# A change to a kernel

A Trainium2 kernel in raw Bass. Each change is traced through the code before it is run; then its result is given, and at the end why.

## The inputs

From the reference program:

~~~python
D_MODEL = 2048
BATCH = 1
SEQ = 256
DEPTH = 1
H_A = 8
DQK_A = 128
DV_A = 256
D_A = H_A * DV_A
QK_A = H_A * DQK_A
CHUNK = 64
CONV_K = 4
H_B = 16
D_NOPE = 128
D_ROPE = 64
D_HQK = D_NOPE + D_ROPE
D_VB = 128
D_B = H_B * D_VB
Q_LORA = 512
KV_LORA = 512
Q_BLOCK = 128
ROPE_THETA = 10000.0
EPS = 1e-6
NEG_INF = -1e30
SPLIT_SIZES = (QK_A, QK_A, D_A, D_A, H_A, H_A, D_A, Q_LORA, KV_LORA, D_ROPE, D_B, D_MODEL, D_MODEL)
N_IN = sum(SPLIT_SIZES)
MIX_WIDTH = D_MODEL
FOURIER_WIDTH = MIX_WIDTH // 2
N_FOURIER_GROUPS = 4
FOURIER_GROUP_DIM = FOURIER_WIDTH // N_FOURIER_GROUPS
ATTN_WIDTH = MIX_WIDTH - FOURIER_WIDTH
HEAD_DIM = 128
N_HEADS = ATTN_WIDTH // HEAD_DIM
WINDOW_DILATIONS = ((128, 1), (512, 4), (2048, 16))
D_FF = 4 * D_MODEL
IN_WIDTH = FOURIER_WIDTH + 3 * ATTN_WIDTH
RMS_EPS = 1e-6
_drawn_inputs = setup_inputs
def setup_inputs(seed=0):
    out = dict(first_inputs(seed))
    for name, value in second_inputs(seed + 1).items():
        if name != "x":
            out[name + "_2"] = value
    return out
def setup_inputs(seed=0):
    import zlib
    import numpy as np
    out = dict(_drawn_inputs(seed))
    spreads = {}
    factors = {'norm_g': 6.729,
     'mlstm_norm_g': 31.607,
     'q_lat_g': 8.0,
     'kv_lat_g': 8.0,
     'q_norm_g': 8.0,
     'k_norm_g': 8.0,
     'norm_mix_g_2': 19.491,
     'norm_mlp_g_2': 19.856,
     'norm_final_g_2': 7.493}
    for name, (base, spread) in spreads.items():
        noise = np.random.default_rng([zlib.crc32(name.encode()), seed]).standard_normal(out[name].shape)
        drawn = base * np.exp(spread * noise) if base else spread * noise
        out[name] = __import__('jax').numpy.asarray(drawn.astype(out[name].dtype))
    for name, factor in factors.items():
        out[name] = (out[name] * factor).astype(out[name].dtype)
    return out
~~~

## The kernel

This version passes the check below. Parts that the changes do not touch are left out, as marked.

~~~python
import concourse.bass as bass
from concourse import mybir
from contextlib import ExitStack, contextmanager
import numpy as np
P = 128
TOK, TT = 256, 2
D = 2048
KT = D // P
CW = 512
H_A, DK_A, DV_A = 8, 128, 256
H_B, D_NOPE, D_ROPE, D_HQK = 16, 128, 64, 192
H_2, HD_2 = 8, 128
# ... lines 13 to 18 left out
PIECE = 2 * CW
RING = 4
# ... lines 21 to 23 left out
UP_W = 256
UP_CHUNKS = D // UP_W
UNITS = 1 + 4 * (4 + 4 + 8 + 4 + 2 + 8) + 14 + 4 * (4 + 4 + 4) + 4 * 8 + 4 * 4 + 4 * N_SLABS * 8
STEPS = 8
SUM_AT = (1, 2, 3)
PAIRS = 2 * N_SLABS - 1
END_ORDER = (2, 3, 0, 1)
# ... lines 31 to 45 stand in the diff
        first.append(len(where))
        if u in SUM_UNITS:
            where += [(u, 0, PIECE, False), (u, PIECE, CW, False), (u, 0, PIECE, True), (u, PIECE, PIECE, True)]
        else:
            where += [(u, 0, PIECE, False), (u, PIECE, PIECE, False)]
    return where, first
WHERE, FIRST_PIECE = _pieces()
PIECES = len(WHERE)
DEEP = FIRST_PIECE[UNITS_MLP]
# ... lines 55 to 65 left out
    at = 0
# ... lines 67 to 84 left out
    for g, at in enumerate(((8, 0), (9, 0), (13, 0), (13, 1), (14, 0), (14, 1), (14, 3), (14, 4))):
# ... lines 86 to 91 left out
        self.n, self.reg, self.step = 0, None, 0
    def add(self, k=1):
        self.n += k
    def at(self, ahead=0):
        v = self.n + ahead
        return v if self.reg is None else self.reg * self.step + v
# ... lines 98 to 110 left out
def build(nc, stream, x_in, consts_in, early_in, params_in, pos_in, dft_in, alibi_in, fg_in, wf_in, z_store, ga_store, gb_store,
# ... lines 112 to 114 left out
    MUL, ADD, SUB, MAX, MIN = ALU.mult, ALU.add, ALU.subtract, ALU.max, ALU.min
    ctx = ExitStack()
    with ctx:
        base = 16512
        K = 1024
        def place(name, shape, dt, kb):
            return nc.alloc_sbuf_tensor_at(name, shape, dt, offset=base + int(kb * K))
        raw = place("raw", [P, RING, 2 * PIECE], f32, 0)
        w_hi = place("w_hi", [P, RING, PIECE], f32r, 32)
        w_lo = place("w_lo", [P, RING, PIECE], f32r, 48)
        a_both = place("a_both", [P, KT, 2, TOK], f32r, 64)
        a_hi, a_lo = a_both[:, :, 0, :], a_both[:, :, 1, :]
        nat = place("nat", [P, TT, D], f32, 96)
# ... lines 128 to 135 left out
        kn_t = place("kn_t", [P, H_B, TOK], f32, 128)
        yb = place("yb", [P, TT, D], f32, 144.25)
        qr_t = place("qr_t", [P, H_B // 2, TOK], f32, 160.25)
        kr_t = place("kr_t", [P, H_B // 2, TOK], f32, 168.25)
        v_b = place("v_b", [P, TT, D], f32, 176.25)
# ... lines 141 to 148 stand in the diff
        gb = place("gb", [P, TT, D], f32, 128)
        x_of = {"r0": place("x_r0", [P, TT, CW], f32, 64), "r1": place("x_r1", [P, TT, CW], f32, 72),
                "k0": place("x_k0", [P, TT, CW], f32, 80), "k2": place("x_k2", [P, TT, CW], f32, 76),
                "q0": place("x_q0", [P, TT, CW], f32, 72), "q1": place("x_q1", [P, TT, CW], f32, 76),
                "q2": place("x_q2", [P, TT, CW], f32, 92), "q3": place("x_q3", [P, TT, CW], f32, 88)}
        roped_of = [place("roped0", [P, TT, CW], f32, 68), place("roped1", [P, TT, CW], f32, 76)]
        shared_of = [place(f"shared{m}", [P, TT, 4 * D_ROPE], f32, kb) for m, kb in enumerate((84, 86, 84, 86))]
# ... lines 156 to 173 left out
        w_hi_end = place("w_hi_end", [P, RING, PIECE], f32r, 64)
        w_lo_end = place("w_lo_end", [P, RING, PIECE], f32r, 80)
        w_hi_deep = place("w_hi_deep", [P, 2, PIECE], f32r, 144.25)
        w_lo_deep = place("w_lo_deep", [P, 2, PIECE], f32r, 152.25)
# ... lines 178 to 180 left out
        w_sum = place("w_sum", [P, 2, 2 * PIECE], f32, 162.25 + 4 * len(SUM_AT))
# ... lines 182 to 193 left out
        at = 192.25
        cst = place("cst", [P, N_CONSTS], f32, at)
        at += N_CONSTS * 4 / K
        par = place("par", [P, N_PARAMS], f32, at)
        at += N_PARAMS * 4 / K
        at = -(-at * K // 32) * 32 / K
# ... lines 200 to 205 stand in the diff
        def little(name, shape, dt=f32):
            nonlocal at
            n = 1
            for s in shape[1:]:
                n *= s
# ... lines 211 to 227 left out
        inv1 = little("inv1", [P, TT])
# ... lines 229 to 258 left out
        tbank = [psum(f"tbank{i}") for i in range(2)]
        bank_a = psum("bank_a")
        bank_b = psum("bank_b")
        parts = (tbank + [bank_a, bank_b], proj)
        parts_in = ([bank_a, bank_b] + tbank, proj)
# ... lines 264 to 272 stand in the diff
        def sem(name):
            return ctx.enter_context(nc.semaphore(name))
        raw_landed = [sem(f"raw_landed{i}") for i in range(RING)]
        w_rounded = sem("w_rounded")
        w_rest = sem("w_rest")
        w_used = sem("w_used")
        proj_read = sem("proj_read")
# ... lines 280 to 290 left out
        dve_seq = sem("dve_seq")
# ... lines 292 to 311 left out
        qk_ready = sem("qk_ready")
        sig = sem("sig")
        gated = sem("gated")
# ... lines 315 to 355 left out
        tile_done = sem("tile_done")
        w_summed = sem("w_summed")
        ms_summed = sem("ms_summed")
        ms_rounded = sem("ms_rounded")
        ms_rest = sem("ms_rest")
# ... lines 361 to 367 stand in the diff
        GATED_IN = 2 + 8 + 8
        def wait(eng, s, value):
            if not isinstance(value, int) or value > 0:
                eng.wait_ge(s, value)
# ... lines 372 to 375 left out
        def _(sp):
            ident_cols = CONSTS["ident"]
            sp.dma_start(cst[:, ident_cols], consts_in[:, ident_cols]).then_inc(ident_ready, 16)
            for c in range(4):
# ... lines 380 to 382 left out
                sp.dma_start(nat[:, :, cols], x_v[:, :, cols]).then_inc(x_ready[c], 16)
# ... lines 384 to 388 left out
            for u in range(RING, UNITS):
                sp.wait_ge(w_rest, FIRST_PIECE[u - RING] + 2)
                sp.dma_start(raw[:, u % RING, :], stream[u]).then_inc(raw_landed[u % RING], 16)
            sp.wait_ge(out_ready, 2)
            sp.dma_start(out_v[:, 0, :], nat[:, 0, :]).then_inc(stored, 16)
            for n, c in ((3, 3), (4, 0)):
                cols = slice(c * CW, (c + 1) * CW)
                sp.wait_ge(out_ready, n)
                sp.dma_start(out_v[:, 1, cols], nat[:, 1, cols]).then_inc(stored, 16)
            sp.wait_ge(stored, 16 * 4)
        @block.gpsimd
        def _(pool):
# ... lines 401 to 406 left out
            asked = Tally()
            def power(dst, src, width):
                asked.add()
                pool.wait_ge(pow_asked, asked.at())
# ... lines 411 to 416 stand in the diff
            for h in range(4):
                power(ml_f[:, :], ml_ms[:, :], TT)
            pool.wait_ge(z_full, 2)
            pool.dma_start(ga_store, z2[:, :, :]).then_inc(z_out, 16)
# ... lines 421 to 426 left out
            for i, r in enumerate((slice(64, P), slice(0, 64))):
# ... lines 428 to 439 left out
            pool.wait_ge(w_used, RING + FIRST_PIECE[1 + 4 * 30 + 14])
# ... lines 441 to 446 left out
            pool.wait_ge(w_used, RING + FIRST_PIECE[1 + 4 * 30 + 14 + 4 * 8] + 1)
            pool.dma_start(yb[:, :, :], x_v).then_inc(x_again, 16)
            pool.wait_ge(gated, GATED_IN + 8)
# ... lines 450 to 454 left out
            pool.wait_ge(w_rest, FIRST_PIECE[SUM_UNITS[-1]] + 4)
# ... lines 456 to 459 left out
        def _(pe):
# ... lines 461 to 487 left out
            def project(hi, lo, k0=0, pieces=NORM_FULL, slot=None, before=None, free=None):
# ... lines 489 to 491 left out
                else:
                    wait(pe, proj_read, chunk.at(-1) * 2)
                for j in range(pieces):
                    if before:
                        before(j)
                    pe.wait_ge(w_rest, piece.at(1))
                    s = place_of(piece.n) if piece.reg is None else piece.n % RING
                    for k in range(2):
                        kt = k0 + 2 * j + k
# ... lines 501 to 507 left out
                    last.then_inc(w_used, 1)
# ... lines 509 to 528 left out
            pe.sem_inc(w_used, RING)
# ... lines 530 to 541 left out
            for j in range(2):
                pe.wait_ge(t_by_dve, 4 * j + 4)
                pe.wait_ge(w_rest, piece.at(1))
                s = piece.n % RING
                for k in range(8):
                    kt = 8 * j + k
# ... lines 548 to 552 left out
                last.then_inc(w_used, 1)
                piece.add()
            chunk.add()
            def gates_slot(j):
                tri, ones = early[:, EARLY["tri"]], early[:, EARLY["ones"]]
                if j == 0:
                    pe.wait_ge(proj_read, 2)
# ... lines 560 to 595 left out
            def plain_step(kt, whole, hi, lo, first=False):
                for h in range(2):
                    pe.wait_ge(w_rest, piece.at(1))
# ... lines 599 to 603 left out
                    last.then_inc(w_used, 1)
                    piece.add()
            def sum_step(kt, whole, mixed, hi, lo, s_hi, s_lo, rest, first, end):
                t0, t1 = slice(0, P), slice(P, TOK)
                a, b = kt, kt + 1
                pe.wait_ge(w_rest, piece.at(1))
                product(mixed[0], hi[:, a, t0], lo[:, a, t0], *weights(0, 0), first=first, end=end)
                product(whole[0], hi[:, b, t0], lo[:, b, t0], *weights(0, 1)).then_inc(w_used, 1)
                piece.add()
                pe.wait_ge(ms_rest, rest)
                pe.wait_ge(w_rest, piece.at(1))
                product(whole[1], s_hi[:, 3, :], s_lo[:, 3, :], *weights(0, 0)).then_inc(w_used, 1)
                piece.add()
                pe.wait_ge(w_rest, piece.at(1))
                product(mixed[1], s_hi[:, 1, :], s_lo[:, 1, :], *weights(0, 0), first=first, end=end)
                product(mixed[3], s_hi[:, 0, :], s_lo[:, 0, :], *weights(0, 1), first=first, end=end).then_inc(w_used, 1)
                piece.add()
                pe.wait_ge(w_rest, piece.at(1))
                product(mixed[2], s_hi[:, 2, :], s_lo[:, 2, :], *weights(0, 0), first=first, end=end)
                product(whole[2], hi[:, b, t1], lo[:, b, t1], *weights(0, 1)).then_inc(w_used, 1)
                piece.add()
            def end_step(kt, whole, hi, lo):
                pe.wait_ge(w_rest, piece.at(2))
                for o in END_ORDER:
                    tok = slice(o // 2 * P, (o // 2 + 1) * P)
                    for h in range(2):
                        last = product(whole[o], hi[:, kt + h, tok], lo[:, kt + h, tok], *weights(h, o % 2), end=(h == 1))
                    if o != END_ORDER[-1]:
                        last.then_inc(part_done, 1)
                last.then_inc(w_used, 2)
                piece.add(2)
            def pair_in(p):
                whole, mixed = parts_in[p % 2], parts_in[1 - p % 2]
                at = SUM_AT_IN[p]
                if p:
                    pe.wait_ge(part_read, 5 * (p - 1) + 1)
# ... lines 640 to 642 left out
                for step in range(STEPS):
                    kt = 2 * ORDER_IN[p][step]
                    if step == at[0]:
                        if p:
                            pe.wait_ge(part_read, 5 * p)
                        else:
# ... lines 649 to 655 stand in the diff
                        plain_step(kt, whole, a_hi, a_lo, first=step == 0)
                chunk.add(2)
            project(a_hi, a_lo, slot=lambda j: stg_slot(j, 4, at=(1, 3)))
            project(a_hi, a_lo)
            for p in range(PAIRS_IN):
                pair_in(p)
            project(a_hi, a_lo, free=(part_read, 5 * (PAIRS_IN - 1) + 1))
            pe.wait_ge(part_read, 5 * PAIRS_IN)
            project(a_hi, a_lo, slot=lambda j: stg_slot(j, 5))
            def mlstm_slot(h):
                def slot(j):
                    if h == 0:
                        stg_slot(j, 6)
                    if j == 1:
                        if h == 0:
                            pe.wait_ge(qk_ready, 8)
# ... lines 672 to 692 left out
            def latent_slot(c, j):
                for kind, m, part in LATENT_GROUPS[c, j]:
# ... lines 695 to 698 left out
                    elif kind == "q":
                        if part == 0:
                            pe.wait_ge(proj_read, 2 * chunk.n)
# ... lines 702 to 711 left out
            def scores_b(h):
# ... lines 713 to 716 left out
                tiles = ((0, P, 0), (1, TOK, P))
# ... lines 718 to 739 left out
            def heads_b(n):
                h, odd = divmod(n, 2)
                if odd and h >= 0:
                    if h == 0:
                        pe.wait_ge(proj_read, 2 * 45)
# ... lines 745 to 772 left out
            y_tail, y_head, y_before = turn(nat, lambda g: pe.wait_ge(gated, GATED_IN + 2 * (g // 2 + 1)))
            projection(b_head, b_before, y_tail)
            r_tail, r_head, r_before = turn(nat, lambda g: pe.wait_ge(res_ready, 2 * (g // 2 + 1)))
# ... lines 776 to 801 left out
            def heads_2(n):
                h, odd = divmod(n, 2)
                if odd and h >= 0:
                    if h == 0:
                        pe.wait_ge(proj_read, 2 * (45 + 12 + 6))
# ... lines 807 to 878 left out
            def project_up(slot=None, before=None):
# ... lines 880 to 882 left out
                for j in range(0, NORM_UP, together):
                    if before:
                        before(j)
                    tiles = [[(4 * (j + i) + k, f, slice(k * UP_W + f * P, k * UP_W + (f + 1) * P))
                              for k in range(4) for f in range(2)] for i in range(together)]
                    for i in range(together):
                        pe.wait_ge(w_rest, piece.at(1 + i))
# ... lines 890 to 892 left out
                    for i in range(together):
# ... lines 894 to 896 left out
                        last.then_inc(w_used, 1)
# ... lines 898 to 901 left out
            def project_last():
                wait(pe, proj_read, chunk.at(-1) * 2)
                begin = piece.n
                for t in range(TT):
                    for j in range(NORM_FULL):
                        s = place_of(begin + j)
                        if t == 0:
                            pe.wait_ge(w_rest, piece.at(1))
                            piece.add()
                        for k in range(2):
                            kt, cols = 2 * j + k, slice(k * CW, (k + 1) * CW)
# ... lines 913 to 920 left out
            def pair(q):
                whole, mixed = parts[q % 2], parts[1 - q % 2]
                if q:
                    pe.wait_ge(part_read, 5 * (PAIRS_IN + q - 1) + 1)
                else:
                    pe.wait_ge(t_by_dve, by_dve.at())
                for step in range(STEPS):
                    if q % 2 == 0:
                        pe.wait_ge(m_rest, up.at() - UP_CHUNKS + step + 1)
                    if step == SUM_AT[0]:
                        if q % 2 == 0:
                            pe.wait_ge(proj_read, chunk.at() * 2)
                        else:
                            pe.wait_ge(part_read, 5 * (PAIRS_IN + q))
# ... lines 935 to 944 left out
            for n in range(N_SLABS):
                for c in range(UP_CHUNKS):
                    up.add()
                    if n and c < 2:
                        pe.wait_ge(part_read, 5 * (PAIRS_IN + 2 * n - 1) + (3, 5)[c])
# ... lines 950 to 956 left out
                else:
                    pe.wait_ge(part_read, 5 * (PAIRS_IN + PAIRS - 1) + 1)
# ... lines 959 to 963 left out
        def _(act):
            piece, done, chunk, tr, seq = Tally(), Tally(), Tally(), Tally(), Tally()
            sums = Tally()
            A = nc.scalar.activation
            def chain(ins):
                ins.then_inc(act_seq, 1)
                seq.add()
                act.wait_ge(act_seq, seq.at())
            def split(n=1):
                for _ in range(n):
# ... lines 974 to 984 left out
                    if not (deep and piece.n >= PIECES - RING):
                        act.wait_ge(w_used, piece.at(RING + 1 - RING_DEEP if deep else 1))
                    s = place_of(piece.n) if piece.reg is None else piece.n % RING
                    A(hi_places[s][:, 0:width], src, ACT.Copy).then_inc(w_rounded, 1)
                    piece.add()
            def pieces(n=NORM_FULL, slot=None, ahead=True):
                for j in range(n):
                    if ahead:
                        split()
                    if slot:
                        slot(j)
                done.add(n)
            def banks():
                act.wait_ge(w_used, done.at(RING))
# ... lines 999 to 1024 left out
            square_sum(scr[:, :], nat[:, 0, :], ss1[:, 0:1])
            split(3)
            square_sum(scr[:, :], nat[:, 1, :], ss1[:, 1:2])
            split()
            done.add(2)
            A(stg2[:, 0, 0:TOK], banks()[0][:, 0:TOK], ACT.Copy).then_inc(proj_read, 2)
# ... lines 1031 to 1038 left out
            acc = [stg2[:, j, :] for j in range(2)]
            sgm = [z2[:, 0, j * CW:(j + 1) * CW] for j in range(2)]
            def conv_slot(j):
# ... lines 1042 to 1045 left out
            def stage(inv, n):
                for t, b in enumerate(banks()):
                    last = A(stg[:, t, :], b[:, :], ACT.Copy, scale=inv[:, t:t + 1])
                    last.then_inc(proj_read, 1)
                act.wait_ge(proj_read, chunk.at() * 2)
                act.sem_inc(staged, 1)
# ... lines 1052 to 1058 stand in the diff
                    round_x_sums(i - 2)
            for i in range(4):
                pieces(slot=exp_slot if i == 0 else lambda j: k_slot(j, i))
                stage(inv1, i + 1)
            tiles = Tally()
# ... lines 1064 to 1070 stand in the diff
                if n:
# ... lines 1072 to 1078 stand in the diff
                        A(stg[:, t, :], joined[:, 2 * t, :], ACT.Sigmoid, scale=inv1[:, t:t + 1]).then_inc(proj_read, 1)
                    else:
                        A(stg2[:, t, :], joined[:, 2 * t + 1, :], ACT.Sigmoid, scale=inv1[:, t:t + 1]).then_inc(sig, 1)
# ... lines 1082 to 1095 stand in the diff
                        if p == 0 and step == 0 and j == 1:
# ... lines 1097 to 1113 stand in the diff
            for p in range(PAIRS_IN):
# ... lines 1115 to 1124 stand in the diff
                stage(inv1, 5 + i)
                for t in range(TT):
                    square_sum(stg2[:, t, :], stg[:, t, :], ss_l[:, i, t:t + 1])
            for h in range(H_A):
                def slot(j, h=h):
                    if h == 0 and 1 <= j <= 2:
                        high(lat_hi, 2 + 2 * j, "kv_lat_g", 2 * (j - 1))
                    if j == 1:
                        act.wait_ge(ml_e, 2 * h + 2)
                        A(stg2[:, 0, 0:384], stg2[:, 0, 0:384], ACT.Exp, scale=-1.0).then_inc(ml_w, 1)
                    if j == 4:
                        act.wait_ge(ml_o, h + 1)
                        for t, b in enumerate((bank_b, bank_a)):
                            A(stg[:, t, 0:DV_A], b[:, 0:DV_A], ACT.Square, accum_out=ml_ss[:, t:t + 1]).then_inc(ml_q, 1)
# ... lines 1139 to 1142 left out
                for t, b in enumerate(banks()):
                    last = A(dst[:, t, (h % 4) * CW:(h % 4 + 1) * CW], b[:, :], ACT.Copy, scale=inv1[:, t:t + 1])
                    last.then_inc(proj_read, 1)
                if h >= 3:
                    act.wait_ge(proj_read, chunk.at() * 2)
                    act.sem_inc(z_full, 1)
            inv_cq, inv_ckv = inv_l[:, 0, :], inv_l[:, 1, :]
            copied = Tally()
            def out_group(dst, scale=None):
# ... lines 1152 to 1154 left out
                if scale is None:
                    A(dst.rearrange("p a b -> p (a b)"), src, ACT.Copy).then_inc(t_by_act, 1)
                else:
                    A(dst.rearrange("p a b -> p (a b)"), src, ACT.Copy, scale=scale).then_inc(t_by_act, 1)
# ... lines 1159 to 1182 left out
            def place_key(h):
                if h < H_B:
                    act.wait_ge(t_by_act, copied.at())
                    r = slice(64 * (h % 2), 64 * (h % 2) + 64)
                    A(k_rot[h % 2][r, :], kr_t[r, h // 2, :], ACT.Copy).then_inc(k_rot_ready, 1)
            def heads_b(n):
                h, odd = divmod(n, 2)
                if not odd and h >= 0:
# ... lines 1191 to 1193 left out
                    A(stg2[:, h % 2, 0:384], b[:, 0:384], ACT.Copy).then_inc(t_by_act, 1)
# ... lines 1195 to 1203 left out
            def squares(c):
# ... lines 1205 to 1209 left out
                for t in range(TT):
                    A(squares_of[name][:, t, :], proj[t0 + t][:, :], ACT.Square,
                      scale=(inv_cq if name[0] in "rq" else inv_ckv)[:, t:t + 1]).then_inc(proj_read, 1)
            for c, name in enumerate(LATENT):
# ... lines 1214 to 1223 left out
                act.wait_ge(proj_read, chunk.n * 2)
                if name[0] == "v":
# ... lines 1226 to 1228 left out
                    A(v_b[:, 1, m * CW:(m + 1) * CW], banks()[1][:, :], ACT.Copy, scale=inv_ckv[:, 1:2]).then_inc(proj_read, 1)
# ... lines 1230 to 1232 left out
                for t, b in enumerate(banks()):
                    last = A(x_of[name][:, t, :], b[:, :], ACT.Copy, scale=(inv_cq if name[0] in "rq" else inv_ckv)[:, t:t + 1])
                    if name[0] == "q":
                        last.then_inc(proj_read, 1)
            assert chunk.n == 45, chunk.n
            for c in range(4):
# ... lines 1239 to 1245 left out
                for t, b in enumerate(banks()):
                    A(nat[:, t, c * CW:(c + 1) * CW], b[:, :], ACT.Copy).then_inc(proj_read, 1)
            act.wait_ge(g_in[0], 16)
            act.wait_ge(g_in[1], 16)
            for c in range(4):
                def slot(j, c=c):
# ... lines 1252 to 1255 left out
                    if j == 6:
                        act.wait_ge(gated, GATED_IN + 2 * c)
                        for t in range(TT):
                            A(stg[:, t, :], ga[:, t, c * CW:(c + 1) * CW], ACT.Sigmoid).then_inc(sig, 1)
                            A(stg2[:, t, :], gb[:, t, c * CW:(c + 1) * CW], ACT.Sigmoid).then_inc(sig, 1)
# ... lines 1261 to 1290 left out
            def heads_2(n):
                h, odd = divmod(n, 2)
                if not odd and h >= 0:
                    b = transposed()
                    wait(act, o_done, H_B + h - 1)
                    A(stg2[:, h % 2, :], b[:, :], ACT.Copy).then_inc(t_by_act, 1)
# ... lines 1297 to 1304 left out
            for i in range(2):
# ... lines 1306 to 1313 left out
                for t, b in enumerate(banks()):
                    A(v2[:, t, i * CW:(i + 1) * CW], b[:, :], ACT.Copy, scale=inv2[:, t:t + 1]).then_inc(proj_read, 1)
            for c in range(2):
# ... lines 1317 to 1324 left out
                for t, b in enumerate(banks()):
                    A(uf[:, t, c * CW:(c + 1) * CW], b[:, :], ACT.Copy, scale=inv2[:, t:t + 1]).then_inc(proj_read, 1)
            split()
            high(a_hi, 4)
            def dft_out(g):
                wait(act, f_r, g - 1)
                act.wait_ge(f_g, g + 1)
                A(g_sb[:, g % 2, :, :].rearrange("p a b -> p (a b)"), proj[g][:, :], ACT.Copy, scale=1.0 / FD).then_inc(f_ge, 1)
            def mapped(g):
                act.wait_ge(f_y, g + 1)
                A(a_hi[:, 8 + 2 * g:10 + 2 * g, :], bank_b[:, :].rearrange("p (a b) -> p a b", a=2),
                  ACT.Copy).then_inc(f_hi, 1)
# ... lines 1337 to 1358 left out
            def round_hidden(c):
                act.wait_ge(up_squared, up.at(c + 1))
                A(m_hi[:, 2 * c:2 * c + 2, :].rearrange("p a b -> p (a b)"), stg2[:, c % 2, :],
                  ACT.Copy).then_inc(m_rounded, 1)
            def round_sums(i):
                act.wait_ge(ms_summed, ms_sums.at(i + 1))
                A(ms_hi[:, i, :, :], ms[:, :, :], ACT.Copy).then_inc(ms_rounded, 1)
# ... lines 1366 to 1368 left out
            def pair(q):
                for step in range(STEPS):
                    def slot(j):
                        if q % 2 == 0 and step == 0 and j == 0:
                            round_hidden(UP_CHUNKS - 1)
                        if step == SUM_AT[-1] + 1 and j == 0:
                            act.wait_ge(w_used, done.at(RING))
                            if q % 2:
                                act.wait_ge(part_read, 5 * (PAIRS_IN + q - 1) + 1)
                            else:
                                act.wait_ge(proj_read, chunk.at() * 2)
                            A(stg[:, 0, :], parts[1 - q % 2][0][:, :], ACT.Copy).then_inc(m_copied, 1)
# ... lines 1381 to 1384 left out
            for n in range(N_SLABS):
                for c in range(UP_CHUNKS):
                    def slot(j):
                        if n and c == 0 and j == 3:
                            act.wait_ge(part_read, 5 * (PAIRS_IN + 2 * n))
# ... lines 1390 to 1400 left out
                    act.wait_ge(w_used, done.at(RING))
                    b = proj_all[:, 2 * (chunk.n % 2):2 * (chunk.n % 2) + 2, TOK:2 * TOK]
                    A(stg[:, c % 2, :].rearrange("p (f t) -> p f t", f=2), b, ACT.Copy).then_inc(crossed, 1)
# ... lines 1404 to 1409 left out
            def slot(j):
                if j in (3, 5):
                    act.wait_ge(part_read, 5 * (PAIRS_IN + PAIRS))
# ... lines 1413 to 1423 left out
            A(nat[:, 1, cols], nat[:, 1, cols], ACT.Copy, scale=inv4[:, 1:2]).then_inc(out_ready_act, 1)
            act.wait_ge(out_ready_act, 1)
            act.dma_start(out_v[:, 1, cols], nat[:, 1, cols]).then_inc(stored, 16)
        @block.vector
        def _(dve):
            piece, done, chunk, tr, seq, his = (Tally() for _ in range(6))
            V = nc.vector
            def chain(ins):
                ins.then_inc(dve_seq, 1)
                seq.add()
                dve.wait_ge(dve_seq, seq.at())
            def split(n=1):
                for _ in range(n):
# ... lines 1437 to 1441 left out
                    if summed:
                        src = w_sums(SUM_UNITS.index(u))[:, at:at + width]
                    dve.wait_ge(w_rounded, piece.at(1))
                    V.tensor_tensor(lo_places[s][:, 0:width], src, hi_places[s][:, 0:width].bitcast(f32),
                                    SUB).then_inc(w_rest, 1)
                    if u + 1 in SUM_UNITS and piece.n == FIRST_PIECE[u]:
                        sum_weights(u + 1)
                    piece.add()
            def sum_weights(u):
                i = SUM_UNITS.index(u)
# ... lines 1452 to 1459 stand in the diff
                chain(V.tensor_tensor(s[:, 2, :], s[:, 0, :], b[:, 2, :], ADD))
                V.tensor_tensor(s[:, 3, :], s[:, 2, :], b[:, 1, :], ADD).then_inc(w_summed, 1)
            def pieces(n=NORM_FULL, slot=None):
                for j in range(n):
                    split()
                    if slot:
                        slot(j)
                done.add(n)
            def banks():
                dve.wait_ge(w_used, done.at(RING))
# ... lines 1470 to 1473 left out
            def low(hi, lo, kt, g=None, i=0, banks=tbank):
# ... lines 1475 to 1478 left out
                if g is None:
                    last = V.tensor_tensor(lo[:, kt:kt + 2, :], b[:, :].rearrange("p (a b) -> p a b", a=2),
                                           hi[:, kt:kt + 2, :].bitcast(f32), SUB)
                else:
                    for f in range(2):
                        last = V.scalar_tensor_tensor(lo[:, kt + f, :], b[:, f * TOK:(f + 1) * TOK], par_c(g, i + f),
                                                      hi[:, kt + f, :].bitcast(f32), MUL, SUB)
# ... lines 1486 to 1488 left out
            dve.sem_inc(gated, 2)
# ... lines 1490 to 1495 left out
            def angles(t):
# ... lines 1497 to 1510 left out
                dve.sem_inc(trig_arg, 1)
# ... lines 1512 to 1536 left out
            def gates_slot(j):
# ... lines 1538 to 1546 left out
                if j == 1:
                    dve.wait_ge(gate_ln, 1)
                    V.scalar_tensor_tensor(lf[:, :, :], sm[:, :, 72:80], 0.0, lf[:, :, :], MIN, SUB).then_inc(lf_ready, 1)
                if j == 2:
                    dve.wait_ge(f_sum, 1)
                    chain(V.tensor_copy(f_nat[:, :, :], bank_a[:, 0:16].rearrange("p (t h) -> p t h", t=2)))
                    V.tensor_tensor(a_nat[:, :, :], sm[:, :, 64:72], f_nat[:, :, :], SUB).then_inc(a_ready, 1)
# ... lines 1554 to 1561 left out
                if j == 5:
# ... lines 1563 to 1566 left out
                    V.tensor_tensor(pick[:, :], cst[:, 0:8], cst[:, 32:40], ADD).then_inc(dve_seq, 1)
                    seq.add()
                    chain(V.tensor_copy(m_parts[0:8, :], m))
                    V.tensor_tensor(m_parts[32:40, :], m, m_parts[0:8, :].bitcast(f32), SUB).then_inc(m_row, 1)
# ... lines 1571 to 1577 left out
            def conv_slot(j, i):
                if j in (1, 3):
                    j //= 2
                    wait(dve, qk_ready, 2 * i)
# ... lines 1582 to 1584 left out
                    for n in range(4):
                        for f in range(2):
# ... lines 1587 to 1593 left out
                            if n < 3:
                                last.then_inc(dve_seq, 1)
                                seq.add()
                        if n < 3:
                            dve.wait_ge(dve_seq, seq.at())
                    last.then_inc(conv_done, 1)
                    dve.wait_ge(conv_done, 2 * i + j + 1)
                    dve.sem_inc(t_by_dve, 1)
                elif j in (5, 6):
                    g = j - 5
                    dve.wait_ge(conv_sig, 2 * i + g + 1)
                    V.tensor_tensor(qk_t[:, 4 * i + 2 * g:4 * i + 2 * g + 2, :].rearrange("p a b -> p (a b)"), acc[g], sgm[g],
                                    MUL).then_inc(qk_ready, 1)
            pieces(slot=gates_slot)
            chunk.add()
            def sum_x(i):
                g = GROUPS_IN[i]
                if i:
                    dve.wait_ge(ms_rest, i)
                chain(V.tensor_tensor(x_whole[:, :].rearrange("p (a b) -> p a b", a=2), a_hi[:, 2 * g:2 * g + 2, :].bitcast(f32),
                                      a_lo[:, 2 * g:2 * g + 2, :].bitcast(f32), ADD))
                m = x_whole[:, :].rearrange("p (b c) -> p b c", b=4)
                V.tensor_tensor(xs[:, 0, :], m[:, 0, :], m[:, 1, :], ADD)
                chain(V.tensor_tensor(xs[:, 1, :], m[:, 1, :], m[:, 3, :], SUB))
                chain(V.tensor_tensor(xs[:, 2, :], m[:, 3, :], xs[:, 0, :], SUB))
# ... lines 1619 to 1625 stand in the diff
                    sum_x(i - 1)
                if i > 1 and j == 0:
                    rest_of_x_sums(i - 2)
            for i in range(3):
# ... lines 1630 to 1647 stand in the diff
                    tiles.add()
                    dve.wait_ge(sig, tiles.at())
                    V.scalar_tensor_tensor(z1[:, t, i * CW:(i + 1) * CW], joined[:, 2 * t + n, :], inv1[:, t:t + 1],
# ... lines 1651 to 1659 stand in the diff
                    if p == 1:
# ... lines 1661 to 1696 stand in the diff
                if i == 0:
                    conv_slot(j, 3)
                    if j == 0:
                        rest_of_x_sums(1)
                elif j in (1, 5):
# ... lines 1702 to 1707 stand in the diff
            for p in range(PAIRS_IN):
# ... lines 1709 to 1717 stand in the diff
                pieces(slot=lat_slot)
                chunk.add()
            mask = cst[:, CONSTS["ml_mask"]]
            dve.wait_ge(cst_ready, 16)
            for h in range(H_A):
                def slot(j, h=h):
# ... lines 1724 to 1728 left out
                    e, pt = stg2[:, 0, 0:384], stg2[:, 1, 0:384]
                    if j == 1:
                        dve.wait_ge(ml_s, h + 1)
                        V.scalar_tensor_tensor(e[:, 0:TOK], bank_b[:, 0:TOK], a_nat[:, 0, h:h + 1], mask, SUB,
                                               MAX).then_inc(ml_e, 1)
                        V.scalar_tensor_tensor(e[:, TOK:384], bank_b[:, P:TOK], a_nat[:, 1, h:h + 1], mask[:, 0:P], SUB,
# ... lines 1735 to 1738 left out
                    if j == 4:
# ... lines 1740 to 1742 left out
                        for t, b in enumerate((bank_b, bank_a)):
                            V.tensor_scalar(ml_t[:, t:t + 1], b[:, DV_A:DV_A + 1], -1.0, None, MUL).then_inc(dve_seq, 1)
                            seq.add()
                        dve.wait_ge(dve_seq, seq.at())
# ... lines 1747 to 1762 left out
            dve.wait_ge(w_used, done.at(RING))
# ... lines 1764 to 1769 left out
            def latent_behind(c, j):
# ... lines 1771 to 1780 left out
                if j == 0:
                    dve.wait_ge(proj_read, chunk.at() * 2)
# ... lines 1783 to 1801 left out
                if j == 1 and kind == "r":
# ... lines 1803 to 1805 left out
                    for t in range(TT):
                        xs, b = heads(x, t), heads(rope_b, t)
# ... lines 1808 to 1845 left out
            def heads_b(n):
                h, odd = divmod(n, 2)
                if not odd:
# ... lines 1849 to 1859 left out
                    V.tensor_reduce(nmax[:, h % 2, 0:1], s[:, 0:P], AX.X, MAX, negate=True).then_inc(dve_seq, 1)
# ... lines 1861 to 1869 left out
            for c in range(len(LATENT)):
# ... lines 1871 to 1875 left out
                if LATENT[c][0] == "v":
# ... lines 1877 to 1879 left out
                    dve.wait_ge(proj_read, chunk.n * 2)
# ... lines 1881 to 2015 left out
            def add_mixed(q, part):
                mixed, n1 = parts[1 - q % 2], 2 * (q % 2)
# ... lines 2018 to 2037 left out
            def add_whole(q):
                whole, n1 = parts[q % 2], 2 * (q % 2)
# ... lines 2040 to 2138 left out
    for step in range(STEPS):
# ... lines 2140 to 2238 left out
~~~

## The check

Each version is built for the chip and then run in the instruction-level simulator with its race detector on. The run must end, and the outputs must be finite and agree with the reference within bounds. A version can fail by a data race, a semaphore race, a deadlock, NaN or inf, wrong values, a read of memory that it has not written, or a refusal by the build. The simulator fills memory that was never written with NaN and refuses most reads of bytes that still belong to an earlier tile. The race detector takes semaphore waits and drains, with what follows from them, as order. Queue order serves between TensorE's matmuls and transposes, except in the row-tile case below; on another engine it does not order a compute instruction's write after an earlier compute instruction's read, whatever the distance. It also counts as data races, when nothing orders them, two engines on one PSUM bank and 32-partition quadrant, reads included; two matmuls from different row tiles of one tiling mode into one bank and quadrant; and two Pool instructions in which different Q7 cores both read or both write the same 16 partitions, the cores being counted from each operand's start partition. A wait on an engine's compute instruction covers its earlier compute instructions. Most reads of SBUF or PSUM bytes last written under another tensor's name are refused, padding included.

## Change 1, to the kernel above

~~~diff
--- before.py
+++ after.py
@@ -31,15 +31,15 @@
 UNITS_MLP = UNITS - N_SLABS * 32
 UNITS_IN = 1 + 4 * 6
 PAIRS_IN = 7
-GROUPS_IN = (1, 4)
-SUM_AT_IN = [(2, 5)] + [(3, 5)] * 4 + [(2, 5)] * 2
-ORDER_IN = [(0, 2, 1, 3, 5, 4, 6, 7) if at[0] == 2 else (0, 2, 3, 1, 5, 4, 6, 7) for at in SUM_AT_IN]
+GROUPS_IN = (1, 4, 5)
+SUM_AT_IN = [(1, 3, 5)] * PAIRS_IN
+ORDER_IN = [(0, 1, 2, 4, 3, 5, 6, 7)] * PAIRS_IN
 def _sum_units():
     units = [UNITS_IN + STEPS * p + i for p in range(PAIRS_IN) for i in SUM_AT_IN[p]]
     first = [UNITS_MLP + 32 * (q // 2) + 16 + STEPS * (q % 2) for q in range(PAIRS)]
     return units + [f + i for f in first for i in SUM_AT]
 SUM_UNITS = _sum_units()
-SUMS_IN = 2 * PAIRS_IN
+SUMS_IN = len(GROUPS_IN) * PAIRS_IN
 def _pieces():
     where, first = [], []
     for u in range(UNITS):
@@ -141,8 +141,12 @@
         xs_hi = place("xs_hi", [P, 2, 4, P], f32r, 144.25)
         xs_lo = place("xs_lo", [P, 2, 4, P], f32r, 148.25)
         joined = place("joined", [P, 4, CW], f32, 152.25)
-        w_sum_vo = place("w_sum_vo", [P, 2, 2 * PIECE], f32, 160.25)
-        w_sum_z = place("w_sum_z", [P, 2, 2 * PIECE], f32, 176.25)
+        xs_hi_2 = place("xs_hi_2", [P, 4, P], f32r, 176.25)
+        xs_lo_2 = place("xs_lo_2", [P, 4, P], f32r, 178.25)
+        xs_hi = [xs_hi[:, 0], xs_hi[:, 1], xs_hi_2[:, :, :]]
+        xs_lo = [xs_lo[:, 0], xs_lo[:, 1], xs_lo_2[:, :, :]]
+        w_sum_vo = place("w_sum_vo", [P, 2 * PIECE], f32, 160.25)
+        w_sum_z = place("w_sum_z", [P, 2 * PIECE], f32, 184.25)
         x_whole = place("x_whole", [P, CW], f32, 188.25)
         xs = place("xs", [P, 4, P], f32, 190.25)
         ga = place("ga", [P, TT, D], f32, 112)
@@ -200,6 +204,7 @@
         stg = place("stg", [P, TT, CW], f32, at)
         stg2 = place("stg2", [P, TT, CW], f32, at + 4)
         at += 8
+        drain_in = {2: stg[:, 0, :], 3: stg[:, 1, :], 0: stg2[:, 0, :], 1: stg2[:, 1, :]}
         x_of["k1"] = x_of["k3"] = stg
         squares_of = {"r0": stg2, "r1": sq_odd, "k0": stg2, "k1": sq_odd, "k2": stg2, "q0": sq_odd, "k3": stg2,
                       "q1": sq_odd, "q2": stg2, "q3": sq_last}
@@ -264,9 +269,9 @@
         x_banks = tbank + [proj[2], proj[3], bank_a, bank_b] + tbank
         ident = cst[:, CONSTS["ident"]]
         def w_sums(i):
-            if i < 2 * 5:
-                return w_sum_vo[:, i % 2, :]
-            return (w_sum_z if i < SUMS_IN else w_sum)[:, i % 2, :]
+            if i < SUMS_IN:
+                return (w_sum_vo if i < len(GROUPS_IN) * 5 else w_sum_z)[:, :]
+            return w_sum[:, i % 2, :]
         def par_c(name, i=0):
             s = PARAMS[name]
             return par[:, s.start + i:s.start + i + 1]
@@ -361,7 +366,7 @@
         part_done = sem("part_done")
         part_read = sem("part_read")
         m_copied = sem("m_copied")
-        whole_added = sem("whole_added")
+        joined_in = [sem(f"joined_in{o}") for o in range(4)]
         out_ready = sem("out_ready")
         out_ready_act = sem("out_ready_act")
         stored = sem("stored")
@@ -411,6 +416,10 @@
                 nc.gpsimd.tensor_tensor(dst, src, neg_half[:, 0:width], ALU.pow).then_inc(pow_done, 1)
             flat = lambda ap: ap.rearrange("p a b -> p (a b)")
             power(inv1[:, :], ms1[:, :], TT)
+            for p in range(PAIRS_IN):
+                for i, o in enumerate(END_ORDER):
+                    pool.wait_ge(part_read, 5 * p + 2 + i)
+                    pool.dma_start(joined[:, o, :], drain_in[o], accum_op=ADD).then_inc(joined_in[o], 16)
             pool.wait_ge(z_full, 1)
             pool.dma_start(z_store, z1[:, :, :]).then_inc(z_out, 16)
             power(flat(inv_l[:, :, :]), flat(ms_l[:, :, :]), 2 * TT)
@@ -649,7 +658,7 @@
                             pe.wait_ge(proj_read, chunk.at() * 2)
                     if step in at:
                         i = at.index(step)
-                        sum_step(kt, whole, mixed, a_hi, a_lo, xs_hi[:, i], xs_lo[:, i], i + 1, i == 0, i == len(at) - 1)
+                        sum_step(kt, whole, mixed, a_hi, a_lo, xs_hi[i], xs_lo[i], i + 1, i == 0, i == len(at) - 1)
                     elif step == STEPS - 1:
                         end_step(kt, whole, a_hi, a_lo)
                     else:
@@ -1052,7 +1061,7 @@
             act.wait_ge(pow_done, 1)
             def round_x_sums(i):
                 act.wait_ge(ms_summed, i + 1)
-                A(xs_hi[:, i, :, :], xs[:, :, :], ACT.Copy).then_inc(ms_rounded, 1)
+                A(xs_hi[i], xs[:, :, :], ACT.Copy).then_inc(ms_rounded, 1)
             def k_slot(j, i):
                 conv_slot(j)
                 if i in (2, 3) and j == 7:
@@ -1064,7 +1073,6 @@
             def v_columns(t, i):
                 return v_a[:, t, 2 * i:2 * i + 2, 0:DV_A]
             def take_v(p, n):
-                act.wait_ge(whole_added, 4 * (p + 1))
                 for t in range(TT):
                     A(v_columns(t, 2 + n), joined[:, 2 * t + n, :].rearrange("p (h d) -> p h d", h=2), ACT.Copy,
                       scale=inv1[:, t:t + 1]).then_inc(proj_read, 1)
@@ -1072,7 +1080,6 @@
                     act.wait_ge(proj_read, chunk.at() * 2)
                     act.sem_inc(v_ready, 8)
             def take_o(p, n):
-                act.wait_ge(whole_added, 4 * (p + 1))
                 for t in range(TT):
                     if n == 0:
                         act.wait_ge(gated, tiles.at(2))
@@ -1082,14 +1089,27 @@
                 if n:
                     tiles.add(2)
             def take_z(p, n):
-                act.wait_ge(whole_added, 4 * (p + 1))
                 for t in range(TT):
                     act.wait_ge(gated, tiles.at(2))
                     A((stg, stg2)[n][:, t, :], joined[:, 2 * t + n, :], ACT.Sigmoid, scale=inv1[:, t:t + 1]).then_inc(sig, 1)
                 tiles.add(2)
             def take(p, n):
                 if p >= 0:
+                    if n == 0:
+                        for o in END_ORDER:
+                            act.wait_ge(joined_in[o], 16 * (p + 1))
                     (take_v if p < 1 else take_o if p < 5 else take_z)(p, n)
+            def drain_pair(p):
+                act.wait_ge(part_read, 5 * p + 1)
+                if p == 0:
+                    act.wait_ge(qk_ready, 8)
+                act.wait_ge(gated, tiles.at(2))
+                for i, o in enumerate(END_ORDER):
+                    if i < 3:
+                        act.wait_ge(part_done, 3 * p + i + 1)
+                    else:
+                        act.wait_ge(w_used, done.at(RING + 2))
+                    A(drain_in[o], parts_in[p % 2][o][:, :], ACT.Copy).then_inc(part_read, 1)
             def pair_in(p):
                 for step in range(STEPS):
                     def slot(j):
@@ -1097,17 +1117,23 @@
                             act.wait_ge(trig_arg, 2)
                             A(sin[:, :, :], sin[:, :, :], ACT.Sin).then_inc(trig, 1)
                             A(cos[:, :, :], cos[:, :, :], ACT.Sin).then_inc(trig, 1)
-                        if step == 0:
+                        if step == 2:
                             take(p - 1, j)
                         if step == SUM_AT_IN[p][-1] + 1 and j == 0:
                             act.wait_ge(w_used, done.at(RING))
                             if p >= 5:
                                 act.wait_ge(gated, tiles.at(2))
                             A(joined[:, 0, :], parts_in[1 - p % 2][0][:, :], ACT.Copy).then_inc(m_copied, 1)
+                    if step == STEPS - 1:
+                        drain_pair(p)
                     pieces(4 if step in SUM_AT_IN[p] else 2, slot=slot)
                 chunk.add(2)
+            def last_x_sums(j):
+                if j == 4:
+                    act.wait_ge(qk_ready, 8)
+                    round_x_sums(2)
             for i in range(2):
-                pieces(slot=conv_slot if i == 0 else None)
+                pieces(slot=conv_slot if i == 0 else last_x_sums)
                 for t, b in enumerate(banks()):
                     A(v_columns(t, i), b[:, :].rearrange("p (h d) -> p h d", h=2), ACT.Copy,
                       scale=inv1[:, t:t + 1]).then_inc(proj_read, 1)
@@ -1115,10 +1141,11 @@
                 pair_in(p)
             for i in range(2):
                 def lat_slot(j, i=i):
-                    if i == 0 and j < 2:
-                        take(PAIRS_IN - 1, j)
-                    if i == 0 and j == 4:
+                    if i == 0 and 3 <= j < 5:
+                        take(PAIRS_IN - 1, j - 3)
+                    if i == 0 and j == 7:
                         act.wait_ge(gated, tiles.at(2))
+                        act.wait_ge(proj_read, chunk.at() * 2)
                     if i and 1 <= j <= 2:
                         high(lat_hi, 2 * (j - 1), "q_lat_g", 2 * (j - 1))
                 pieces(slot=lat_slot)
@@ -1452,8 +1479,9 @@
                 dve.wait_ge(raw_landed[u % RING], (u // RING + 1) * 16)
                 b = raw[:, u % RING, :].rearrange("p (b c) -> p b c", b=4)
                 s = w_sums(i).rearrange("p (b c) -> p b c", b=4)
-                if i > 1:
-                    dve.wait_ge(w_rest, FIRST_PIECE[SUM_UNITS[i - 2]] + 4)
+                reader = i - (1 if i < SUMS_IN else 2)
+                if reader >= 0 and (i < SUMS_IN) == (reader < SUMS_IN):
+                    dve.wait_ge(w_rest, FIRST_PIECE[SUM_UNITS[reader]] + 4)
                 V.tensor_tensor(s[:, 0:2, :], b[:, 0:3:2, :], b[:, 3, :].unsqueeze(1).to_broadcast([P, 2, CW]),
                                 ADD).then_inc(w_summed, 1)
                 dve.wait_ge(w_summed, 2 * i + 1)
@@ -1619,7 +1647,7 @@
                 V.tensor_tensor(xs[:, 3, :], m[:, 2, :], xs[:, 2, :], ADD).then_inc(ms_summed, 1)
             def rest_of_x_sums(i):
                 dve.wait_ge(ms_rounded, i + 1)
-                V.tensor_tensor(xs_lo[:, i, :, :], xs[:, :, :], xs_hi[:, i, :, :].bitcast(f32), SUB).then_inc(ms_rest, 1)
+                V.tensor_tensor(xs_lo[i], xs[:, :, :], xs_hi[i].bitcast(f32), SUB).then_inc(ms_rest, 1)
             def k_slot(j, i):
                 conv_slot(j, i)
                 if i > 0 and j == 4:
@@ -1630,18 +1658,15 @@
                 pieces(slot=lambda j: k_slot(j, i))
                 chunk.add()
             tiles = Tally()
-            def take_o(n):
-                if n == 0:
-                    return
+            def take_o(t):
                 i = tiles.n // 2
-                for t in range(TT):
-                    tiles.add()
-                    dve.wait_ge(sig, tiles.at())
-                    chain(V.tensor_tensor(stg2[:, t, :], stg2[:, t, :], stg[:, t, :], MUL))
-                    V.scalar_tensor_tensor(nat[:, t, i * CW:(i + 1) * CW], joined[:, 2 * t + 1, :], inv1[:, t:t + 1],
-                                           stg2[:, t, :], MUL, MUL).then_inc(gated, 1)
-                    dve.wait_ge(gated, tiles.at(2))
-                    dve.sem_inc(proj_read, 1)
+                tiles.add()
+                dve.wait_ge(sig, tiles.at())
+                chain(V.tensor_tensor(stg2[:, t, :], stg2[:, t, :], stg[:, t, :], MUL))
+                V.scalar_tensor_tensor(nat[:, t, i * CW:(i + 1) * CW], joined[:, 2 * t + 1, :], inv1[:, t:t + 1],
+                                       stg2[:, t, :], MUL, MUL).then_inc(gated, 1)
+                dve.wait_ge(gated, tiles.at(2))
+                dve.sem_inc(proj_read, 1)
             def take_z(n):
                 i = (tiles.n - 8) // 2
                 for t in range(TT):
@@ -1651,9 +1676,9 @@
                                            (stg, stg2)[n][:, t, :], MUL, MUL).then_inc(gated, 1)
                     dve.wait_ge(gated, tiles.at(2))
                     dve.sem_inc(proj_read, 1)
-            def take(p, n):
+            def take(p, half):
                 if p >= 1:
-                    (take_o if p < 5 else take_z)(n)
+                    (take_o if p < 5 else take_z)(half)
             def join_mixed(p, part):
                 mixed, m = parts_in[1 - p % 2], joined
                 if part == 0:
@@ -1661,36 +1686,24 @@
                         dve.wait_ge(proj_read, chunk.at() * 2)
                     dve.wait_ge(m_copied, p + 1)
                     chain(V.tensor_tensor(m[:, 2, :], mixed[2][:, :], m[:, 0, :], ADD))
-                    V.tensor_tensor(m[:, 1, :], mixed[1][:, :], m[:, 2, :], ADD).then_inc(dve_seq, 1)
+                    V.scalar_tensor_tensor(m[:, 1, :], mixed[1][:, :], -1.0, m[:, 2, :], MUL, SUB).then_inc(dve_seq, 1)
                     seq.add()
                 else:
-                    chain(V.tensor_tensor(m[:, 2, :], mixed[3][:, :], m[:, 2, :], ADD))
-                    V.tensor_tensor(m[:, 3, :], mixed[1][:, :], m[:, 2, :], ADD).then_inc(part_read, 1)
-            def join_whole(p):
-                whole = parts_in[p % 2]
-                dve.wait_ge(dve_seq, seq.at())
-                dve.wait_ge(part_read, 5 * p + 1)
-                for i, o in enumerate(END_ORDER):
-                    if i < 3:
-                        dve.wait_ge(part_done, 3 * p + i + 1)
-                    else:
-                        dve.wait_ge(w_used, done.at(RING + 2))
-                    V.tensor_tensor(joined[:, o, :], whole[o][:, :], joined[:, o, :],
-                                    SUB if o in (1, 2) else ADD).then_inc(part_read, 1)
-                dve.wait_ge(part_read, 5 * p + 5)
-                dve.sem_inc(whole_added, 4)
+                    dve.wait_ge(dve_seq, seq.at())
+                    chain(V.scalar_tensor_tensor(m[:, 2, :], mixed[3][:, :], -1.0, m[:, 2, :], MUL, SUB))
+                    V.tensor_tensor(m[:, 3, :], mixed[1][:, :], m[:, 2, :], SUB).then_inc(part_read, 1)
             def pair_in(p):
                 at = SUM_AT_IN[p]
                 for step in range(STEPS):
                     def slot(j):
                         if p == 0 and step == 3 and j == 0:
                             rope_k()
-                        if step == 0:
-                            take(p - 1, j)
+                        if step == 2 and j == 1:
+                            take(p - 1, 0)
+                        if step == 4 and j == 0:
+                            take(p - 1, 1)
                         if step == at[-1] + 1:
                             join_mixed(p, j)
-                    if step == STEPS - 1:
-                        join_whole(p)
                     pieces(4 if step in at else 2, slot=slot)
                 chunk.add(2)
             def v_slot(j, i):
@@ -1702,6 +1715,10 @@
                     if j == 1:
                         dve.wait_ge(early_ready, 16)
                     angles(j // 4)
+                elif j == 2:
+                    sum_x(2)
+                elif j == 6:
+                    rest_of_x_sums(2)
             for i in range(2):
                 pieces(slot=lambda j: v_slot(j, i))
                 chunk.add()
@@ -1709,9 +1726,9 @@
                 pair_in(p)
             for i in range(2):
                 def lat_slot(j, i=i):
-                    if i == 0 and j < 2:
-                        take(PAIRS_IN - 1, j)
-                        if j:
+                    if i == 0 and 3 <= j < 5:
+                        take(PAIRS_IN - 1, j - 3)
+                        if j == 4:
                             dve.sem_inc(z_full, 1)
                     if i and 1 <= j <= 2:
                         low(lat_hi, lat_lo, 2 * (j - 1), "q_lat_g", 2 * (j - 1))
~~~

### Trace

1. The hunks in order.
 - Constants: three groups, SUM_AT_IN (1,3,5) for all seven pairs, one ORDER_IN, SUMS_IN 14 to 21.
 - Placement: xs_hi_2 at 176.25, xs_lo_2 at 178.25, w_sum_vo single (160.25, 8 KiB), w_sum_z single at 184.25.
 - drain_in maps the four outputs to stg and stg2 halves.
 - w_sums(i) picks one buffer per phase.
 - whole_added becomes four joined_in semaphores.
 - Pool issues 28 accumulating DMAs into joined.
 - PE takes xs_hi[i].
 - Act: take moves to step 2, drain_pair is new, last_x_sums is new, lat_slot shifts by three.
 - DVE: sum_weights waits, rest_of_x_sums, take_o per token tile, join_mixed with signs, join_whole removed, v_slot sums group 2.

2. Piece counts. UNITS_IN is 25. Each pair has 8 units, three of them sums with 4 pieces, so 5·2+12=22 pieces. Act and DVE both use `pieces(4 if step in ... else 2)`, and PE's sum_step adds 4, plain_step 2, end_step 2. FIRST_PIECE is derived from SUM_UNITS. The counts agree. GATED_IN is unchanged, the later bases use PAIRS_IN, and both stay valid.

3. ORDER_IN is (0,1,2,4,3,5,6,7). Steps 1, 3, 5 map to pairs 1, 4, 5, which equals GROUPS_IN (1,4,5). The unit order in `stream` is packed by the left-out host lines, which can use ORDER_IN. Matching holds: sum i uses xs_hi[i] with g=GROUPS_IN[i].

4. SBUF overlap. w_sum_vo: 2·PIECE·4 = 8 KiB, 160.25 to 168.25. w_sum_z: 184.25 to 192.25, over x_whole (188.25, 2 KiB) and xs (190.25, 2 KiB). xs_hi_2 is 176.25 to 178.25, xs_lo_2 to 180.25; [P,4,P] f32r is 2 KiB, so no overlap. w_sum_z is first written for i=15, in pair 5, long after xs was last read by rest_of_x_sums(2), on the same DVE engine, and by Act round_x_sums(2). DVE waited ms_rounded 3, and PE waited ms_rest 3, so order follows: later DVE writes follow waits on w_used-fed chains. The old w_sum_z at 176.25 to 192.25 also covered xs, so the region's other tenants in that phase were already accepted. What else lives at 176.25 in this phase is partly left out (lines 128 to 135 and 156 to 193); v_b is later.

5. sum_weights waits. reader = i−1 inside the input phase. For i=15, i<SUMS_IN and reader 14 <SUMS_IN: waits w_rest at the last piece of sum 14. For i=21, reader 19 <21 while 21 is not, so no wait; i=22 likewise reader 20. Their buffer is w_sum, first used long after sums 19 and 20 were read. Is sum_weights(u) called late enough? It is called by DVE at piece FIRST_PIECE[u-1], after the split of the first piece of unit u−1. The earlier sum is two steps back, so its four pieces are already issued; wait on FIRST_PIECE+4 is met by DVE's own past increments. No deadlock. Act reads w_sum for its hi copy before DVE's rest waits w_rounded, so the wait covers Act. For i=3 of pair p+1, step 1, u−1 is step 0: fine. w_summed parity 2i+1 remains because each sum adds two. The w_sums of the later phase uses i%2, with i starting at 21 rather than 14: consistent across users.

6. Does Act's left-out split depend on w_summed? It uses SUM_UNITS.index(u), so it scales.

7. Third x sum. DVE v_slot i=1: angles at j=1,5; sum_x(2) at j=2; `dve.wait_ge(ms_rest, 2)` needs rest_of_x_sums(1), which ran at i==0, j==0. Then Act at j==4 waits ms_summed 3, rounds, ms_rounded 3; DVE j==6 writes xs_lo[2], ms_rest 3. Act's wait on qk_ready 8 covers whatever tenant held 176.25; DVE sets qk_ready at conv_slot(j,3) during i=0, so it is already passed. Is a_lo for group 5 ready? All a_lo was written by then, since projections of full K precede.
 Was `if i == 0 ... elif j in (1,5) ... elif j == 2` well nested? The chain is if i==0 / elif, so j==2 and j==6 only run at i=1. Correct.

8. Signs. Old: m2 = mixed2+m0; m1 = mixed1+m2; m2' = mixed3+m2; m3 = mixed1+m2'. Whole: o in (1,2) gave whole−joined, else whole+joined. New needs joined[1] = −(mixed1+m2): `(mixed1·−1) − m2` gives that. joined[2] = −(mixed3+m2_old): `(mixed3·−1) − m2` gives −m2'. joined[3] = mixed1 − (−m2') = mixed1+m2'. joined[0] = mixed0. All correct, then add drains.
 PSUM inputs: one per instruction, legal.
 Order inside part 1: m1 reads m2 on DVE with inc dve_seq, and part 1 waits dve_seq before overwriting m2. Good.

9. PE part_read counting: per pair 1 from join_mixed and 4 from drain, total 5. part_read is incremented by DVE for 5p+1 and Act for 5p+2..5p+5. Act waits part_read 5p+1 before draining, and DVE's next increment 5(p+1)+1 comes after mixed of pair p+1, which PE gates with `pe.wait_ge(part_read, 5 * p)`. So ordered. Pool waits 5p+2+i: met only by the i-th drain in order, Act increments complete in order. Good.

10. Accumulating DMA: joined[o] += drain_in[o]. Issued by Pool, SWDGE, as the Trainium skill's DMA page requires for accumulate. Pool's wait part_read ≥5p+2 covers join_mixed's write of joined (5p+1), with joined 1's write before. joined[:,0] was written by Act's m_copied, waited by DVE. Four semaphores keep one in-flight DMA each, so 16(p+1) is exact. Reuse of joined: pair p+1's `A(joined[:,0])` at step 6 comes after the takes at step 2 on Act, and what orders it is Act's `w_used` wait just before it, through Act's own later splits. DVE's writing of joined 2,1,3 after take: DVE waits proj_read chunk·2 in join_mixed when p == 1, for take_v; take_o's Act reads of joined come no later than the sig increments that DVE waits for. take_o's DVE reads are its own; DVE waits gated inside. For p≥5 Act waits gated. Pending take_o(1) at step 4 precedes step 6.

11. drain_in buffers stg/stg2 as holders. Pair p+1 drain at step 7 overwrites stg after the DMA of pair p read it: Act waited joined_in at step 2. The gates in stg (take_o's sigmoid) are read by DVE: Act waits gated tiles(2). The sigmoid write at step 2 into stg: DMA reads done via joined_in. But which takes hold state across pairs? take_o n==0 writes `stg[:, t, :]` sigmoid, n==1 writes stg2; both in one pair, consumed at DVE step 2 and 4 of the same pair.

12. take_o timing: is the old pairing n=0: sigmoid of o part, n=1: sig inc? DVE take(p−1, 0) handles t=0, at step 2 j==1, and take(…,1) at step 4 j==0 handles t=1. `dve.wait_ge(sig, tiles)`: Act increments sig t=0, t=1 in take_o n=1 at step 2 j==1. Act n=0 waits `gated ≥ tiles.at(2)`; pending tiles are all earlier. Act progress to step 2 j=1 needs no DVE beyond. But take_z: `take_z(n)` n=0 at DVE step 2, n=1 at step 4. Act take_z(n=1) at step 2 j==1 waits gated tiles.at(2) where tiles includes n=0's two; DVE does n=0 at step 2 j==1, after its own split of the piece that falls in that turn. Act's split for that piece precedes its slot, so DVE reaches it.

13. Question: does Act at step 2 j=0, waiting for joined_in, deadlock? Step 7's drain ran before step 7's pieces: `drain_pair(p)` comes before `pieces(2)` for step 7. It waits part_done 3p+1..3, which need PE's end_step at step 7, needing w_rest for step 7's two pieces: `pe.wait_ge(w_rest, piece.at(2))`. Those pieces are split by Act inside pieces() after drain_pair, unless splits run ahead.

14. On that point, the old DVE join_whole sat likewise before step 7's pieces, and it waited `w_used, done.at(RING+2)` for step 7's own pieces. So splits run ahead: Act's pre-loop has split(3), split() and further leading splits (`pieces` calls split() first, then slot). Printed Act leads: `split(3)`, `split()`, done.add(2): a lead of at least two, and `m_copied` waiting w_used done.at(RING) at step[-1]+1, j==0 fits. With DVE `split` similarly ahead in left-out lines, and DVE's join_whole having passed, DVE had issued step 7's pieces before it, which required Act's w_rounded for them. The Act lead is likely at least equal to DVE's, though this does not show it. So Act's drain likely does not block step 7's pieces.

15. Act's split needs w_used of RING back; the lead at drain leaves nothing it owes PE for step 7. DVE's lead must likewise be free: before step 7, DVE runs join_mixed at step 6, with `m_copied` from Act step 6 j=0. Part 1 at j=1 gives 5p+1. Fine.

16. p=0's drain waits qk_ready 8 because stg2 is acc for conv; conv's last DVE reads finish at qk_ready 8. stg's earlier tenant was k staging; PE's transposes of stg via stg_slot(j,4) in the projections preceding: PE reads of stg finished before PE's pair 0 step 7, which part_done implies. stg_slot(j,5) and (j,6) lie after the pairs and read stg filled by latent stage.

17. Latent part: Act `stage(inv1, 5)` writes stg after j==7's waits gated and proj_read. The z sigmoid in stg has been consumed: gated. lat take at j=3,4, with Act n=1 at j=4 waiting for DVE n=0 at j=3. stage's act.wait proj_read chunk·2: take_z's DVE adds proj_read 2 per n, 4 per pair, chunk.add(2). For p=6 they occur at j=3,4 before the stage's increment. proj_read for take_v: Act 2 per n. Mixed producers: Act's stage increments after the proj_read wait at j==7, which closes the semaphore race. take_o: 2 total from Act in n==0? The removed DVE loop gave 2 and Act's `joined[:, 2*t]` sigmoid is visible only in part; unchanged.

18. PE transition: `project(..., free=(part_read, 5*(PAIRS_IN-1)+1))` and the wait 5·PAIRS_IN are unchanged. PE's later project waits proj_read chunk.at(-1)*2, which takes at j=3 and j=4 satisfy later than before: the next-but-one project needs chunk −1. The first latent project uses free; the second waits part_read only; none needs takes early.

19. Pool instruction queue: between power(inv1) and z_full, waits follow in order; the other Pool DMAs there come after z_full, reached after all pairs. z_full's first increment is DVE's at j==4. Lines 401 to 406 sit ahead and were passed before.

20. Forecast: the riskiest new access is the accumulating DMA into joined; it closes by the `part_read` wait before it and `joined_in[o]` at 16(p+1) after it. For DVE's read of joined at take, order flows through sig from Act. Every traced wait has its increment; a pass is expected, with residue on the unseen tenant of 176.25 and the splits' lead.

Verdict before the run: it passes the check (chance of passing: 71 in 100).

### Result

The version passed the check. It also gave the right result on a Trainium2 chip.

## Why change 1 passed

A near version failed with a semaphore race:

~~~text
SemaphoreRace: Activation (I-12992) increments semaphore 107:proj_read from 42 to 43 and is not ordered after PE (I-3391)'s wait for it >= 42, which can be met by DVE (I-16346) (incremented it to 42) and also by this update: on hardware the wait may pass after either.
~~~

From that version to this one:

~~~diff
--- before.py
+++ after.py
@@ -1146,4 +1146,5 @@
                     if i == 0 and j == 7:
                         act.wait_ge(gated, tiles.at(2))
+                        act.wait_ge(proj_read, chunk.at() * 2)
                     if i and 1 <= j <= 2:
                         high(lat_hi, 2 * (j - 1), "q_lat_g", 2 * (j - 1))
~~~

After the seven pairs, `proj_read` changes incrementer. `UNITS_IN = 1 + 4 * 6` gives 1 + 6 chunks and the pairs add 14, so `chunk.at() * 2` is 42. The last increments up to 42 come from DVE's `take_z`, which signals `gated`, waits on it, and only then runs `dve.sem_inc(proj_read, 1)`. Act's next increment, 42 to 43, comes from `stage(inv1, 5 + i)`. PE's second latent `project` has no `free=`, and waits `chunk.at(-1) * 2` = 42, the likely wait in the message.

The near version had only `act.wait_ge(gated, tiles.at(2))`. That covers the DVE product but not the later `sem_inc`, so Act's increment could arrive before DVE's last one and satisfy PE's wait in its place. That is what the message reports: >= 42 can be met by DVE and also by Activation. The added `act.wait_ge(proj_read, chunk.at() * 2)` makes Act see 42 before it makes 43. The rule, that a wait must not be satisfiable by an unordered increment in place of one that it counts, comes from the message.

The other new risk is the accumulating DMA into `joined`. It is fenced by `part_read` before it and `joined_in[o]` at `16 * (p + 1)` after it, one semaphore per output.

The trace in hindsight. The forecast was right. Step 17 decided it: "closes the semaphore race" names the added `proj_read` wait, though not the PE wait for 42. Step 18 is false in "the second waits part_read only": that `project` call also waits `chunk.at(-1) * 2` = 42, the very wait at risk. Step 17 is false in "visible only in part": the Act line with `.then_inc(proj_read, 1)` is printed whole, two per pair beside DVE's two. Step 5's "two steps back" fails across pairs, where step 5 to the next step 1 is four units; its conclusion holds. Step 14's split lead and step 4's tenants of 176.25 rested on left-out lines; the pass settles both doubts.

To carry over. When a change makes one engine take over incrementing a semaphore from another, check that the new incrementer's first increment is ordered after the old one's last, for instance by a wait for its final value of that same semaphore, or after the wait that counts it; a wait on a flag raised before the old engine's `sem_inc` does not order it.
